# A change to a kernel

A Trainium2 kernel in Tile. Each change is traced through the code before it is run; then its result is given, and at the end why.

## The inputs

From the reference program:

~~~python
D_MODEL = 2048
BATCH = 1
SEQ = 256
DEPTH = 2
HEAD_DIM = 64
A_HEADS = 16
A_KV_HEADS = 2
A_REP = A_HEADS // A_KV_HEADS
A_WINDOW = 128
B_HEADS = 16
B_PATTERNS = ((128, 1), (512, 4), (2048, 16))
BLK = 128
NUM_BUCKETS = 32
REL_MAX_DISTANCE = 2048
N_ATTN_HEADS = A_HEADS + B_HEADS
A_WIDTH = A_HEADS * HEAD_DIM
A_KV_WIDTH = A_KV_HEADS * HEAD_DIM
B_WIDTH = B_HEADS * HEAD_DIM
EVEN_MIX = A_WIDTH + B_WIDTH
EVEN_IN = 2 * A_WIDTH + 2 * A_KV_WIDTH + 4 * B_WIDTH
C_WIDTH = 2 * D_MODEL
C_GROUPS = 16
C_GROUP_DIM = C_WIDTH // C_GROUPS
C_CHUNK = 128
C_IN = 3 * C_WIDTH
N_EVEN = (DEPTH + 1) // 2
N_ODD = DEPTH // 2
EPS = 1e-6
NEG = -1e30
SCALE = HEAD_DIM ** -0.5
kernel_name = 'hybrid_swa_dilated_sgu_trunk'
_first_inputs = setup_inputs
_drawn_inputs = setup_inputs
def setup_inputs(seed: int = 0) -> dict:
    key = jax.random.key(seed)
    ks = jax.random.split(key, 14)
    f32 = jnp.float32
    nrm = lambda k, shape, sc: jax.random.normal(k, shape, f32) * sc
    return {
        'x': nrm(ks[0], (BATCH, SEQ, D_MODEL), 1.0),
        'ev_ln_g': 1.0 + nrm(ks[1], (N_EVEN, D_MODEL), 0.01),
        'ev_w_in': nrm(ks[2], (N_EVEN, D_MODEL, EVEN_IN), D_MODEL ** -0.5),
        'ev_qk_g': 1.0 + nrm(ks[3], (N_EVEN, 4, HEAD_DIM), 0.01),
        'ev_sinks': nrm(ks[4], (N_EVEN, A_HEADS), 1.0),
        'ev_w_out': nrm(ks[5], (N_EVEN, EVEN_MIX, D_MODEL), EVEN_MIX ** -0.5),
        'od_ln_g': 1.0 + nrm(ks[6], (N_ODD, D_MODEL), 0.01),
        'od_w_in': nrm(ks[7], (N_ODD, D_MODEL, C_IN), D_MODEL ** -0.5),
        'od_v_g': 1.0 + nrm(ks[8], (N_ODD, C_WIDTH), 0.01),
        'od_w_s': nrm(ks[9], (N_ODD, C_GROUPS, C_CHUNK, C_CHUNK), C_CHUNK ** -0.5),
        'od_b_s': 1.0 + nrm(ks[10], (N_ODD, C_GROUPS, C_CHUNK), 0.01),
        'od_w_out': nrm(ks[11], (N_ODD, C_WIDTH, D_MODEL), C_WIDTH ** -0.5),
        'rel_bias': nrm(ks[12], (NUM_BUCKETS, N_ATTN_HEADS), 0.2),
    }
def setup_inputs(seed=0):
    import zlib
    import numpy as np
    out = dict(_first_inputs(seed))
    spreads = {}
    factors = {'ev_ln_g': 8.0,
     'ev_qk_g': 8.0,
     'ev_sinks': 7.087,
     'od_ln_g': 8.0,
     'od_v_g': 8.0,
     'od_b_s': 8.0}
    for name, (base, spread) in spreads.items():
        noise = np.random.default_rng([zlib.crc32(name.encode()), seed]).standard_normal(out[name].shape)
        drawn = base * np.exp(spread * noise) if base else spread * noise
        out[name] = __import__('jax').numpy.asarray(drawn.astype(out[name].dtype))
    for name, factor in factors.items():
        out[name] = (out[name] * factor).astype(out[name].dtype)
    return out
def setup_inputs(seed=0):
    import zlib
    import numpy as np
    out = dict(_drawn_inputs(seed))
    spreads = {}
    factors = {'ev_sinks': 4.726, 'od_ln_g': 3.608, 'od_v_g': 8.0, 'od_b_s': 7.08}
    for name, (base, spread) in spreads.items():
        noise = np.random.default_rng([zlib.crc32(name.encode()), seed]).standard_normal(out[name].shape)
        drawn = base * np.exp(spread * noise) if base else spread * noise
        out[name] = __import__('jax').numpy.asarray(drawn.astype(out[name].dtype))
    for name, factor in factors.items():
        out[name] = (out[name] * factor).astype(out[name].dtype)
    return out
~~~

## The kernel

This version passes the check below.

~~~python
from contextlib import ExitStack
import numpy as np
import concourse.bass as bass
import concourse.tile as tile
from concourse import mybir
from concourse._compat import with_exitstack
from concourse.masks import make_identity
F32 = mybir.dt.float32
F32R = mybir.dt.float32r
I32 = mybir.dt.int32
AF = mybir.ActivationFunctionType
ALU = mybir.AluOpType
AX = mybir.AxisListType
P = 128
S = 256
D = 2048
KT = D // P
DH = 64
EVEN_IN = 6400
CW = 4096
EPS = 1e-6
NEG = -1e30
SCALE = DH ** -0.5
NBUCKET = 32
MAXD = 2048
L1, L2, WAIT0, WQ, X0, XW = 3, 5, 20, 2, 4, 8
@with_exitstack
def trunk(ctx, tc, x, xT, ev_g, w_in0, w_kva, qk_g, sinks, w_out0, od_g, w_in1, v_g, w_sT, b_s,
          w_out1, bias, badd, tri, out):
    nc = tc.nc
    cons = ctx.enter_context(tc.tile_pool(name="cons", bufs=1))
    wpool = ctx.enter_context(tc.tile_pool(name="wpool", bufs=4))
    big = ctx.enter_context(tc.tile_pool(name="big", bufs=31))
    mid = ctx.enter_context(tc.tile_pool(name="mid", bufs=9))
    dram = ctx.enter_context(tc.tile_pool(name="dram", bufs=1, space=bass.MemoryType.DRAM))
    tiny = ctx.enter_context(tc.tile_pool(name="tiny", bufs=4))
    ps = ctx.enter_context(tc.tile_pool(name="ps", bufs=1, space=bass.MemoryType.PSUM))
    def c4(shape, name, dt=F32):
        return big.tile(shape, dt, tag="c4", name=name)
    def m2(shape, name):
        return mid.tile(shape, F32, tag="m2", name=name)
    uid = [0]
    def nm(s):
        uid[0] += 1
        return f"{s}{uid[0]}"
    banks = {"g": [0, 1, 2, 3], "s": [4, 5], "t": [6], "u": [7], "x": [5, 6], "m": [7],
             "p1": [0], "p5": [1], "p7": [2], "p6": [3], "p3": [4], "p2": [0], "p4": [3], "z": [1, 2, 4, 7]}
    turn = {}
    def psum(tag, bufs=1):
        n = turn[tag] = turn.get(tag, -1) + 1
        b = banks[tag][n % len(banks[tag])]
        return ps.tile([P, 512], F32, tag=f"b{b}", name=nm(tag))
    def rsqrt(xin, n, scale):
        a = tiny.tile([P, n], F32, tag=f"ra{n}", name=nm("ra"))
        nc.vector.tensor_scalar(a, xin, scale, EPS, op0=ALU.mult, op1=ALU.add)
        y = tiny.tile([P, n], F32, tag=f"ry{n}", name=nm("ry"))
        nc.vector.tensor_scalar(y.bitcast(I32), a.bitcast(I32), -0.5, float(0x5F3759DF),
                                op0=ALU.mult, op1=ALU.add)
        t = tiny.tile([P, n], F32, tag=f"rt{n}", name=nm("rt"))
        for _ in range(3):
            nc.vector.tensor_tensor(t, y, y, op=ALU.mult)
            nc.vector.scalar_tensor_tensor(t, t, -0.5, a, op0=ALU.mult, op1=ALU.mult)
            nc.vector.scalar_tensor_tensor(y, t, 1.5, y, op0=ALU.add, op1=ALU.mult)
        return y
    def wtile(w, kt, cw, fine=False):
        raw = wpool.tile([P, 2, 512], F32, tag="wraw", bufs=6, name=nm("wraw"))
        src = w[kt // 2].rearrange("p (k n) -> p k n", k=2)
        step = 1 if fine else 2
        for j in range(0, 2, step):
            nc.sync.dma_start(raw[:, j:j + step, :cw], src[:, j:j + step, :])
        hi = wpool.tile([P, 2, 512], F32R, tag="whi", name=nm("whi"))
        lo = wpool.tile([P, 2, 512], F32R, tag="wlo", name=nm("wlo"))
        for j in range(0, 2, step):
            js = slice(j, j + step)
            nc.scalar.copy(hi[:, js, :cw], raw[:, js, :cw])
            nc.vector.tensor_tensor(lo[:, js, :cw], raw[:, js, :cw], hi[:, js, :cw].bitcast(F32),
                                    op=ALU.subtract)
        return hi, lo
    def split(raw):
        hi = wpool.tile([P, 2, 512], F32R, tag="whi", name=nm("whi"))
        lo = wpool.tile([P, 2, 512], F32R, tag="wlo", name=nm("wlo"))
        nc.scalar.copy(hi, raw)
        nc.vector.tensor_tensor(lo, raw, hi.bitcast(F32), op=ALU.subtract)
        return hi, lo
    fillers = []
    def fill():
        while fillers:
            try:
                next(fillers[0])
                return
            except StopIteration:
                fillers.pop(0)
    def gemm(aT, nkt, w, cw, pre=None, last=None):
        tag = "z" if last else "g"
        acc = [(psum(tag), 0, 0, cw), (psum(tag), 1, 0, cw)]
        ends = {0: nkt - 1, 1: nkt - 3 if last else nkt - 1}
        for k0 in range(0, nkt, 2):
            if pre is not None:
                pre(k0)
            fine = pre is not None and k0 == 0
            whi, wlo = wtile(w, k0, cw, fine)
            if last and k0 == nkt - 2:
                last(acc.pop()[0])
                h = cw // 2
                acc += [(psum(tag), 1, 0, h), (psum(tag), 1, h, cw)]
            work = [(g, k) for g in acc for k in range(2)]
            if fine:
                work.sort(key=lambda t: t[1])
            for n, ((bank, tt, a, b), k) in enumerate(work):
                kt = k0 + k
                ah, al = aT(kt)
                sl = slice(tt * P, (tt + 1) * P)
                st, en = kt == 0, kt in (nkt - 1, ends[tt])
                if b - a < cw:
                    st = k == 0
                o = bank[:, :b - a]
                nc.tensor.matmul(o, ah[:, sl], whi[:, k, a:b], start=st, stop=False)
                nc.tensor.matmul(o, ah[:, sl], wlo[:, k, a:b], start=False, stop=False)
                nc.tensor.matmul(o, al[:, sl], whi[:, k, a:b], start=False, stop=en)
                if n % 2:
                    fill()
        return acc if last else [g[0] for g in acc]
    def quarter(aT, tt, odd):
        def get(j):
            h, l = aT(2 * j + odd)
            return h[:, tt * P:(tt + 1) * P], l[:, tt * P:(tt + 1) * P]
        return get
    def form(sT, f):
        def get(j):
            h, l = sT(j // 2)
            return h[:, f, j % 2, :], l[:, f, j % 2, :]
        return get
    def quarter_tile(w, c, k, b, name, pool=True):
        t = (c4([P, 2, 512], nm(name)) if pool else
             wpool.tile([P, 2, 512], F32, tag="wraw", bufs=6, name=nm(name)))
        eng = nc.gpsimd if pool else nc.sync
        eng.dma_start(t, w[c][b:b + 2, :, k * 512:(k + 1) * 512].rearrange("j p n -> p j n"))
        return t
    def product(bank, a, parts, s, start, stop):
        hi, lo = parts
        for r in range(2):
            ah, al = a(2 * s + r)
            nc.tensor.matmul(bank, ah, hi[:, r, :], start=start and r == 0, stop=False)
            nc.tensor.matmul(bank, ah, lo[:, r, :], start=False, stop=False)
            nc.tensor.matmul(bank, al, hi[:, r, :], start=False, stop=stop and r == 1)
        fill()
    def tiles(aT, singles):
        for w, c, kt0, nkt, take in singles:
            acc = [psum("x"), psum("x")]
            for k0 in range(kt0, kt0 + nkt, 2):
                whi, wlo = wtile(w[c], k0, 512)
                for tt in range(2):
                    for k in range(2):
                        ah, al = aT(k0 + k)
                        sl = slice(tt * P, (tt + 1) * P)
                        st, en = k0 + k == kt0, k0 + k == kt0 + nkt - 1
                        nc.tensor.matmul(acc[tt], ah[:, sl], whi[:, k, :], start=st, stop=False)
                        nc.tensor.matmul(acc[tt], ah[:, sl], wlo[:, k, :], start=False, stop=False)
                        nc.tensor.matmul(acc[tt], al[:, sl], whi[:, k, :], start=False, stop=en)
                    fill()
                last = k0 + 2 == kt0 + nkt
                if last:
                    take(c, acc)
                yield last
    def pair_first(aT, sT, w, c0, c1, blk, box):
        a = {"p1": quarter(aT, 0, 0), "p5": form(sT, 0), "p3": form(sT, 3), "p6": form(sT, 1),
             "p7": form(sT, 2)}
        bank = {}
        add = lambda o, i: nc.vector.tensor_tensor(o, o, i, op=ALU.add)
        def load(s):
            b = blk + 2 * s
            return (quarter_tile(w, c0, 0, b, "b11"), quarter_tile(w, c1, 0, b, "b12"),
                    quarter_tile(w, c1, 1, b, "b22"))
        nxt = load(0)
        yield
        for s in range(4):
            b11, b12, b22 = nxt
            box["t2"].append(b11)
            for p in ("p1", "p5", "p3", "p6", "p7"):
                if s == 0:
                    bank[p] = psum(p)
                if p == "p5":
                    add(b11, b12)
                elif p == "p6":
                    add(b11, b22)
                elif p == "p7":
                    add(b12, b22)
                raw = b22 if p == "p3" else b12 if p == "p7" else b11
                product(bank[p], a[p], split(raw), s, s == 0, s == 3)
                if s < 3 and p == "p3":
                    nxt = load(s + 1)
                if s == 3 and p == "p6":
                    p1, u2 = (m2([P, 512], nm(k)) for k in ("p1", "u2"))
                    nc.scalar.copy(p1, bank["p1"])
                    nc.vector.tensor_tensor(u2, p1, bank["p6"], op=ALU.subtract)
                    xs = m2([P, 512], nm("xs"))
                    nc.vector.tensor_tensor(xs, u2, bank["p5"], op=ALU.add)
                if s == 3 and p == "p7":
                    u3 = m2([P, 512], nm("u3"))
                    nc.vector.tensor_tensor(u3, u2, bank["p7"], op=ALU.add)
                    box["take_neg"](c1, (xs, xs), (bank["p3"], bank["p7"]))
                    box["sums"] = (p1, u3)
                yield
    def pair_rest(aT, w, c0, blk, box):
        a2, a4 = quarter(aT, 0, 1), quarter(aT, 1, 1)
        p2, p4 = psum("p2"), psum("p4")
        for s in range(4):
            t2 = box["t2"][s]
            b21 = quarter_tile(w, c0, 1, blk + 2 * s, "b21", False)
            product(p2, a2, split(b21), s, s == 0, s == 3)
            yield
            nc.vector.tensor_tensor(t2, t2, b21, op=ALU.add)
            product(p4, a4, split(t2), s, s == 0, s == 3)
            if s == 3:
                box["take2"](c0, box["sums"], (p2, p4))
            yield
    def mix(products, n, singles, m):
        done, hold = 0, 0
        for i in range(n):
            next(products)
            hold -= 1
            while done < (i + 1) * (m - 2) // n and hold <= 0:
                done += 1
                if next(singles):
                    hold = 2
        while done < m:
            done += 1
            next(singles)
    def pair_beside(aT, sT, w, c0, c1, kt0, singles, lead, n1, n2, take_neg, take2):
        box = {"t2": [], "take_neg": take_neg, "take2": take2}
        ch = tiles(aT, singles)
        at = lambda kt: aT(kt0 + kt)
        first = pair_first(at, sT, w, c0, c1, kt0 // 2, box)
        for i in range(lead):
            if i == 2:
                next(first)
            next(ch)
        mix(first, 20, ch, n1)
        mix(pair_rest(at, w, c0, kt0 // 2, box), 8, ch, n2)
        assert next(ch, None) is None
    wz = cons.tile([P, P], F32, name="wz")
    nc.vector.memset(wz, 0.0)
    wa = cons.tile([P, 1], F32, name="wa")
    nc.scalar.activation(wa, wz[:, 0:1], AF.Copy)
    warm = psum("t", 1)
    for _ in range(11):
        nc.tensor.matmul(warm[:, 0:P], wz, wz, start=True, stop=True)
    g0 = cons.tile([P, KT], F32, name="g0")
    nc.scalar.dma_start(g0, ev_g)
    ident = cons.tile([P, P], F32, name="ident")
    make_identity(nc, ident)
    hT = [None] * 4
    xTt = [None] * 4
    def load_hT(kt):
        q, r = divmod(kt, 4)
        if r == 0:
            hT[q] = (c4([P, 4, S], nm("hTh"), F32R), c4([P, 4, S], nm("hTl"), F32R))
            xTt[q] = c4([P, 4, S], nm("xT"))
        raw = xTt[q]
        nc.sync.dma_start(raw[:, r:r + 2, :],
                          xT[kt // 2].rearrange("p (k t) -> p k t", k=2))
        hi, lo = hT[q]
        for j in range(r, r + 2):
            gk = g0[:, 4 * q + j:4 * q + j + 1]
            nc.scalar.activation(hi[:, j, :], raw[:, j, :], AF.Copy, scale=gk)
            nc.vector.scalar_tensor_tensor(lo[:, j, :], raw[:, j, :], gk, hi[:, j, :].bitcast(F32),
                                           op0=ALU.mult, op1=ALU.subtract)
    def hTk(kt):
        hi, lo = hT[kt // 4]
        return hi[:, kt % 4, :], lo[:, kt % 4, :]
    ss0 = cons.tile([P, 2, 4], F32, name="ss0")
    def row_squares(tt, j):
        xp = xps.pop(0)
        nc.scalar.activation(xp, xp, AF.Square, accum_out=ss0[:, tt, j:j + 1])
    xps = []
    def load_x(tt):
        for j in range(4):
            xps.append(m2([P, 512], nm("xp")))
            nc.sync.dma_start(xps[-1], x[tt * P:(tt + 1) * P, j * 512:(j + 1) * 512])
    def row_rstd(ss, n, name):
        s2 = cons.tile([P, 2], F32, name=name + "s")
        nc.vector.tensor_reduce(s2, ss, axis=AX.X, op=ALU.add)
        r = rsqrt(s2, 2, 1.0 / n)
        keep = cons.tile([P, 2], F32, name=name)
        nc.vector.tensor_copy(keep, r)
        return keep
    def evac(acc, cw, func=AF.Copy, name="z", rs=None):
        z = c4([P, 2, 512], nm(name))
        for tt in range(2):
            nc.scalar.activation(z[:, tt, :cw], acc[tt][:, :cw], func, scale=rs[:, tt:tt + 1])
        return z
    def headnorm(z, nh):
        sq = c4([P, 2, 512], nm("sq"))
        w = nh * DH
        nc.gpsimd.tensor_tensor(sq[:, :, :w], z[:, :, :w], z[:, :, :w], op=ALU.mult)
        s = tiny.tile([P, 2 * nh], F32, tag=f"hs{nh}", name=nm("hs"))
        nc.vector.tensor_reduce(s.rearrange("p (t h) -> p t h", t=2),
                                sq[:, :, :w].rearrange("p t (h d) -> p t h d", d=DH),
                                axis=AX.X, op=ALU.add)
        r = rsqrt(s, 2 * nh, 1.0 / DH)
        return r
    def scaled(z, r, nh):
        w = nh * DH
        nc.gpsimd.tensor_tensor(
            z[:, :, :w].rearrange("p t (h d) -> p t h d", d=DH),
            z[:, :, :w].rearrange("p t (h d) -> p t h d", d=DH),
            r.rearrange("p (t h) -> p t h", t=2).unsqueeze(3).broadcast_to([P, 2, nh, DH]),
            op=ALU.mult)
    def pair_T(z, p0, n):
        tp = psum("t", 1)
        for j in range(n):
            for tt in range(2):
                nc.tensor.transpose(tp[:, j * 256 + tt * P:j * 256 + (tt + 1) * P],
                                    z[:, tt, (p0 + j) * P:(p0 + j + 1) * P], ident)
        return tp[:, :n * 256].rearrange("p (a t) -> p a t", a=n)
    def q_T(z, scale, box):
        q0 = c4([P, 4, P], nm("q0"))
        q1 = c4([P, 2, 4, P], nm("q1"), F32R)
        box.extend((q0, q1))
        for p0 in range(0, 4, 2):
            tp = pair_T(z, p0, 2)
            ps_ = slice(p0, p0 + 2)
            nc.scalar.activation(q1[:, 0, ps_, :], tp[:, :, P:2 * P], AF.Copy, scale=scale)
            nc.vector.scalar_tensor_tensor(q1[:, 1, ps_, :], tp[:, :, P:2 * P], scale,
                                           q1[:, 0, ps_, :].bitcast(F32),
                                           op0=ALU.mult, op1=ALU.subtract)
            nc.scalar.activation(q0[:, ps_, :], tp[:, :, 0:P], AF.Copy, scale=scale)
            yield
            yield
    def k_T(z, npair, box):
        k0 = c4([P, npair, P], nm("k0"))
        kh = c4([P, npair, S], nm("kh"), F32R)
        kl = c4([P, npair, S], nm("kl"), F32R)
        box.extend((k0, kh, kl))
        for p0 in range(0, npair, 2):
            tp = pair_T(z, p0, 2)
            ps_ = slice(p0, p0 + 2)
            nc.scalar.copy(kh[:, ps_, :], tp)
            nc.vector.tensor_tensor(kl[:, ps_, :], tp, kh[:, ps_, :].bitcast(F32), op=ALU.subtract)
            nc.scalar.copy(k0[:, ps_, :], tp[:, :, 0:P])
            yield
            yield
    def qk_norm(z):
        scaled(z, headnorm(z, 8), 8)
        return z
    def ka_norm(z):
        r = headnorm(z, 2)
        dup = c4([P, 2, 256], nm("kdup"))
        for j in range(2):
            nc.gpsimd.tensor_tensor(
                dup[:, :, j * 128:(j + 1) * 128].rearrange("p t (c d) -> p t c d", c=2),
                z[:, :, j * DH:(j + 1) * DH].unsqueeze(2).broadcast_to([P, 2, 2, DH]),
                r.rearrange("p (t h) -> p t h", t=2)[:, :, j:j + 1].unsqueeze(3)
                .broadcast_to([P, 2, 2, DH]),
                op=ALU.mult)
        return dup
    def bias_tile(mix, h):
        bt = c4([P, 4, 256], nm("bias"))
        nc.scalar.copy(bt, ba[:, mix:mix + 1, :].broadcast_to([P, 4, 256]))
        nc.gpsimd.dma_start(bt, bias[(mix * 16 + h) // 4].rearrange("p (h k) -> p h k", h=4),
                            accum_op=ALU.add)
        return bt
    def attention(mix, h0, first_bias, qTb, kTb, vfn, ydst):
        (q0, q1), (k0, kh, kl) = qTb, kTb
        bts = [first_bias, None]
        st = {}
        grp = {}
        def scores(i0):
            if i0 % 4 == 0:
                nmx = tiny.tile([P, 4, 2], F32, tag="nmx", name=nm("nmx"))
                mx = tiny.tile([P, 4, 2], F32, tag="mx", name=nm("mx"))
                l = tiny.tile([P, 4, 2], F32, tag="l", name=nm("l"))
                grp[i0 // 4] = (bts[i0 // 4], mx, nmx, l)
            bt, mx, nmx, l = grp[i0 // 4]
            pq = i0 // 2
            kp = (h0 + i0) // 8 if mix == 0 else pq
            sps = [psum("s", 2), psum("s", 2)]
            halves = [slice(0, 64), slice(64, 128)]
            for qpart, kpart, st_, en_ in ((0, kh, True, False), (0, kl, False, False),
                                           (1, kh, False, True)):
                for sp, half in zip(sps, halves):
                    nc.tensor.matmul(sp[:, 0:256], q1[half, qpart, pq, :], kpart[half, kp, :],
                                     start=st_, stop=en_)
            for sp, half in zip(sps, halves):
                nc.tensor.matmul(sp[:, 256:384], q0[half, pq, :], k0[half, kp, :],
                                 start=True, stop=True)
            for i, sp in zip((i0, i0 + 1), sps):
                h = h0 + i
                j = i % 4
                sb = m2([P, 384], nm("sb"))
                nc.vector.tensor_tensor_reduce(out=sb[:, 0:256], in0=sp[:, 0:256],
                                               in1=bt[:, j, :],
                                               scale=1.0, scalar=NEG, op0=ALU.add, op1=ALU.max,
                                               accum_out=mx[:, j, 1:2])
                nc.vector.tensor_tensor_reduce(out=sb[:, 256:384], in0=sp[:, 256:384],
                                               in1=bt[:, j, P:2 * P],
                                               scale=1.0, scalar=NEG, op0=ALU.add, op1=ALU.max,
                                               accum_out=mx[:, j, 0:1])
                if mix == 0:
                    nc.vector.tensor_scalar(nmx[:, j, :], mx[:, j, :], snk[:, h:h + 1], -1.0,
                                            op0=ALU.max, op1=ALU.mult)
                else:
                    nc.vector.tensor_scalar(nmx[:, j, :], mx[:, j, :], -1.0, None, op0=ALU.mult)
                pr = m2([P, 384], nm("pr"))
                nc.scalar.activation(pr[:, 0:256], sb[:, 0:256], AF.Exp, bias=nmx[:, j, 1:2],
                                     accum_out=l[:, j, 1:2])
                nc.scalar.activation(pr[:, 256:384], sb[:, 256:384], AF.Exp,
                                     bias=nmx[:, j, 0:1], accum_out=l[:, j, 0:1])
                st[i] = pr
        def ptrans(i):
            pr = st[i]
            tp = psum("t", 1)
            for b in range(3):
                nc.tensor.transpose(tp[:, b * P:(b + 1) * P], pr[:, b * P:(b + 1) * P], ident)
            pt = m2([P, 384], nm("pt"))
            nc.scalar.copy(pt, tp[:, 0:384])
            st[i] = pt
        ub = {}
        def pv(i):
            pt = st.pop(i)
            if i % 4 == 0:
                ub[0] = psum("u", 1)
            up = ub[0].rearrange("p (t h d) -> p t h d", t=2, d=DH)
            j = i % 4
            v0, v1 = vfn(i)
            nc.tensor.matmul(up[:, 0, j, :], pt[:, 256:384], v0, start=True, stop=True)
            nc.tensor.matmul(up[:, 1, j, :], pt[:, 0:128], v0, start=True, stop=False)
            nc.tensor.matmul(up[:, 1, j, :], pt[:, 128:256], v1, start=False, stop=True)
            if j == 3:
                _, mx, nmx, l = grp[i // 4]
                if mix == 0:
                    es = tiny.tile([P, 4, 2], F32, tag="es", name=nm("es"))
                    hh = h0 + i - 3
                    nc.vector.tensor_tensor(es, nmx,
                                            snk[:, hh:hh + 4].unsqueeze(2).broadcast_to([P, 4, 2]),
                                            op=ALU.add)
                    nc.scalar.activation(es, es, AF.Exp)
                    nc.vector.tensor_tensor(l, l, es, op=ALU.add)
                r = tiny.tile([P, 4, 2], F32, tag="rl", name=nm("rl"))
                nc.vector.reciprocal(r, l)
                yv = ydst.rearrange("p t (h d) -> p t h d", d=DH)[:, :, i - 3:i + 1, :]
                nc.vector.tensor_tensor(yv, up,
                                        r.rearrange("p h t -> p t h").unsqueeze(3)
                                        .broadcast_to([P, 2, 4, DH]), op=ALU.mult)
        for i in range(0, 8 + L2 + 1, 2):
            if i < 8:
                scores(i)
                if i == 0:
                    bts[1] = bias_tile(mix, h0 + 4)
            yield
            for k in (i, i + 1):
                if L1 <= k < 8 + L1:
                    ptrans(k - L1)
                if L2 <= k < 8 + L2:
                    pv(k - L2)
            yield
    def split_T(y, yT, q, tags):
        hi, lo = c4([P, 4, S], nm("yTh"), F32R), c4([P, 4, S], nm("yTl"), F32R)
        for p0 in range(0, 4, 2):
            tp = psum(*tags[(p0 // 2) % len(tags)])
            for j in range(2):
                for tt in range(2):
                    nc.tensor.transpose(tp[:, j * 256 + tt * P:j * 256 + (tt + 1) * P],
                                        y[:, tt, (p0 + j) * P:(p0 + j + 1) * P], ident)
            hs = hi[:, p0:p0 + 2, :].rearrange("p a t -> p (a t)")
            ls = lo[:, p0:p0 + 2, :].rearrange("p a t -> p (a t)")
            nc.scalar.copy(hs, tp)
            nc.vector.tensor_tensor(ls, tp, hs.bitcast(F32), op=ALU.subtract)
            if p0:
                yT[q] = (hi, lo)
            yield
            if len(tags) == 1:
                yield
    QA, GA, QB, KB, VB, GB = 0, 2, 4, 6, 8, 10
    yT0 = [None] * 4
    def gate_y(q, y, gate):
        nc.gpsimd.tensor_tensor(y, y, gate, op=ALU.mult)
        for _ in range(3):
            yield
        yield from split_T(y, yT0, q, [("t", 1)])
    in0 = lambda c, pre=None: gemm(hTk, KT, w_in0[c], 512, pre)
    acc = in0(QA, load_hT)
    box = []
    def first_evac():
        for _ in range(X0):
            yield
        for tt in range(2):
            load_x(tt)
            for _ in range(XW):
                yield
            for j in range(4):
                row_squares(tt, j)
                yield
        rs = row_rstd(ss0, D, "rstd0")
        box.append(rs)
        box.append(evac(acc, 512, rs=rs, name="qa"))
    fillers.append(first_evac())
    accq = in0(QA + 1)
    while len(box) < 2:
        fill()
    rs, zq = box
    zq1 = evac(accq, 512, rs=rs, name="qa")
    qk_norm(zq)
    acc1 = gemm(hTk, KT, w_kva, 256)
    qkg = cons.tile([P, 4], F32, name="qkg")
    nc.scalar.dma_start(qkg, qk_g)
    snk = cons.tile([P, 16], F32, name="snk")
    nc.scalar.dma_start(snk, sinks)
    ba = cons.tile([P, 2, 256], F32, name="ba")
    nc.scalar.dma_start(ba, badd.rearrange("m p k -> p m k"))
    gain = cons.tile([P, 2], F32, name="gain")
    for m in range(2):
        nc.vector.scalar_tensor_tensor(gain[:, m:m + 1], qkg[:, 2 * m:2 * m + 1], SCALE,
                                       qkg[:, 2 * m + 1:2 * m + 2], op0=ALU.mult, op1=ALU.mult)
    zkv = evac(acc1, 256, rs=rs, name="kva")
    dup = ka_norm(zkv)
    qk_norm(zq1)
    kTa = []
    ya = [None, None]
    yb = [None, None]
    def va(g):
        return lambda i: (zkv[:, 0, 128 + g * DH:128 + (g + 1) * DH],
                          zkv[:, 1, 128 + g * DH:128 + (g + 1) * DH])
    def attn_a(g, z):
        bt = bias_tile(0, 8 * g)
        if g == 0:
            for _ in range(WAIT0):
                yield
            yield from k_T(dup, 2, kTa)
        qTb = []
        yield from q_T(z, gain[:, 0:1], qTb)
        ya[g] = c4([P, 2, 512], nm("ya"))
        for _ in range(WQ):
            yield
        yield from attention(0, 8 * g, bt, qTb, kTa, va(g), ya[g])
    def attn_b(g, zq, zk, zv):
        bt = bias_tile(1, 8 * g)
        qTb, kTb = [], []
        yield from k_T(zk, 4, kTb)
        yield from q_T(zq, gain[:, 1:2], qTb)
        yb[g] = c4([P, 2, 512], nm("yb"))
        def vf(i):
            return zv[:, 0, i * DH:(i + 1) * DH], zv[:, 1, i * DH:(i + 1) * DH]
        for _ in range(WQ):
            yield
        yield from attention(1, 8 * g, bt, qTb, kTb, vf, yb[g])
    def gates(mix, g):
        base = GB if mix else GA
        gt = evac(in0(base + g), 512, AF.Silu, rs=rs, name="gt")
        def later():
            yield from gate_y(2 * mix + g, (yb if mix else ya)[g], gt)
        fillers.append(later())
    fillers.append(attn_a(0, zq))
    fillers.append(attn_a(1, zq1))
    gates(0, 0)
    gates(0, 1)
    for g in range(2):
        z = []
        for base in (KB, QB, VB):
            z.append(evac(in0(base + g), 512, rs=rs, name="zb"))
            if base != VB:
                qk_norm(z[-1])
        fillers.append(attn_b(g, z[1], z[0], z[2]))
    gates(1, 0)
    gates(1, 1)
    g1 = cons.tile([P, KT], F32, name="g1")
    nc.scalar.dma_start(g1, od_g)
    hT1 = [None] * 4
    ss1 = cons.tile([P, 2, 4], F32, name="ss1")
    def yTk(yT):
        def get(kt):
            while yT[kt // 4] is None:
                fill()
            return yT[kt // 4][0][:, kt % 4, :], yT[kt // 4][1][:, kt % 4, :]
        return get
    xq = [None] * 4
    xd = [[dram.tile([P, 512], F32, name=f"xd{q}{tt}") for tt in range(2)] for q in range(4)]
    def load_res(q):
        xq[q] = c4([P, 2, 512], nm("xq"))
        nc.gpsimd.dma_start(xq[q], x[:, q * 512:(q + 1) * 512].rearrange("(t p) n -> p t n", t=2))
    def resid(q, acc):
        for tt in range(2):
            xs = xq[q][:, tt, :]
            nc.vector.tensor_tensor(xs, acc[tt], xs, op=ALU.add)
            junk = m2([P, 512], nm("junk"))
            nc.scalar.activation(junk, xs, AF.Square, accum_out=ss1[:, tt, q:q + 1])
            nc.gpsimd.dma_start(xd[q][tt], xs)
    def res(q, tt):
        r = m2([P, 512], nm("res"))
        nc.gpsimd.dma_start(r, xd[q][tt])
        return r
    sT1 = [None] * 4
    def next_hT(q):
        hf = c4([P, 4, S], nm("hf"))
        for p0 in range(0, 4, 2):
            tp = psum("m")
            for j in range(2):
                for tt in range(2):
                    c = (p0 + j) * P
                    nc.tensor.transpose(tp[:, j * 256 + tt * P:j * 256 + (tt + 1) * P],
                                        xq[q][:, tt, c:c + P], ident)
            for j in range(2):
                kt = 4 * q + p0 + j
                nc.scalar.activation(hf[:, p0 + j, :], tp[:, j * 256:(j + 1) * 256], AF.Copy,
                                     scale=g1[:, kt:kt + 1])
            yield
        hi, lo = c4([P, 4, S], nm("hTh"), F32R), c4([P, 4, S], nm("hTl"), F32R)
        nc.scalar.copy(hi, hf)
        nc.vector.tensor_tensor(lo, hf, hi.bitcast(F32), op=ALU.subtract)
        hT1[q] = (hi, lo)
        yield
        sT1[q] = sums(hf)
    def sums(hf):
        e = hf.rearrange("p (j k) (t n) -> p j k t n", k=2, t=2)
        a11, a12, a21, a22 = (e[:, :, k, t, :] for t in range(2) for k in range(2))
        sf = c4([P, 4, 2, P], nm("sf"))
        tt = nc.vector.tensor_tensor
        tt(sf[:, 0], a22, a21, op=ALU.subtract)
        tt(sf[:, 1], sf[:, 0], a11, op=ALU.add)
        tt(sf[:, 2], a11, a21, op=ALU.subtract)
        tt(sf[:, 3], sf[:, 1], a12, op=ALU.subtract)
        sh, sl = c4([P, 4, 2, P], nm("sh"), F32R), c4([P, 4, 2, P], nm("sl"), F32R)
        nc.scalar.copy(sh, sf)
        nc.vector.tensor_tensor(sl, sf, sh.bitcast(F32), op=ALU.subtract)
        return sh, sl
    def sTk(sT):
        def get(q):
            while sT[q] is None:
                fill()
            return sT[q]
        return get
    load_res(0)
    for q in range(4):
        if q < 3:
            load_res(q + 1)
        acc = gemm(yTk(yT0), KT, w_out0[q], 512)
        resid(q, acc)
        fillers.append(next_hT(q))
    rs1 = row_rstd(ss1, D, "rstd1")
    trit = cons.tile([P, P], F32, name="trit")
    nc.scalar.dma_start(trit, tri)
    bst = cons.tile([P, 16], F32, name="bst")
    nc.scalar.dma_start(bst, b_s)
    nrs1 = cons.tile([P, 2], F32, name="nrs1")
    nc.vector.tensor_scalar(nrs1, rs1, -1.0, None, op0=ALU.mult)
    in1 = lambda c: gemm(yTk(hT1), KT, w_in1[c], 512)
    ssv = cons.tile([P, 2, 8], F32, name="ssv")
    vt = [None] * 8
    def have_v(c, v):
        c -= 8
        for tt in range(2):
            junk = m2([P, 512], nm("junk"))
            nc.scalar.activation(junk, v[:, tt, :], AF.Square, accum_out=ssv[:, tt, c:c + 1])
        gv = m2([P, 512], nm("gv"))
        nc.gpsimd.dma_start(gv, v_g[:, c * 512:(c + 1) * 512])
        nc.gpsimd.tensor_tensor(v, v, gv.unsqueeze(1).broadcast_to([P, 2, 512]), op=ALU.mult)
        vt[c] = v
    def take(c, acc):
        have_v(c, evac(acc, 512, AF.Gelu, rs=rs1, name="v"))
    def take_sums(c, ap, bank, scale):
        v = c4([P, 2, 512], nm("v"))
        for tt in range(2):
            nc.vector.tensor_tensor(v[:, tt, :], ap[tt], bank[tt], op=ALU.add)
            nc.scalar.activation(v[:, tt, :], v[:, tt, :], AF.Gelu, scale=scale[:, tt:tt + 1])
        have_v(c, v)
    take_neg = lambda *t: take_sums(*t, nrs1)
    take2 = lambda *t: take_sums(*t, rs1)
    pair_beside(yTk(hT1), sTk(sT1), w_in1, 8, 9, 0,
                [(w_in1, c, 0, KT, take) for c in (10, 11, 12, 13, 14)], 10, 20, 10, take_neg, take2)
    take(15, in1(15))
    ws = []
    for j in range(2):
        t = c4([P, 8, P], nm("ws"))
        nc.gpsimd.dma_start(t, w_sT[j].rearrange("s (g t) -> s g t", g=8))
        nc.gpsimd.tensor_tensor(t, t, trit.unsqueeze(1).broadcast_to([P, 8, P]), op=ALU.mult)
        wsh, wsl = c4([P, 8, P], nm("wsh"), F32R), c4([P, 8, P], nm("wsl"), F32R)
        nc.scalar.copy(wsh, t)
        nc.vector.tensor_tensor(wsl, t, wsh.bitcast(F32), op=ALU.subtract)
        ws.append((wsh, wsl))
    rsv = row_rstd(ssv, CW, "rstdv")
    yT1 = [None] * 8
    def sgu(c, u, gate):
        y = c4([P, 2, 512], nm("y"))
        vh, vl = c4([P, 2, 512], nm("vh"), F32R), c4([P, 2, 512], nm("vl"), F32R)
        for n in range(2):
            nc.scalar.activation(vh[:, n, :], vt[c][:, n, :], AF.Copy, scale=rsv[:, n:n + 1])
            nc.vector.scalar_tensor_tensor(vl[:, n, :], vt[c][:, n, :], rsv[:, n:n + 1],
                                           vh[:, n, :].bitcast(F32),
                                           op0=ALU.mult, op1=ALU.subtract)
        wsh, wsl = ws[c // 4]
        yield
        for gi in range(2):
            sp = psum("s", 2)
            o = sp.rearrange("p (n c) -> p n c", n=2)
            cs = slice(gi * 256, (gi + 1) * 256)
            g = (2 * c + gi) % 8
            nc.tensor.matmul(o, wsh[:, g, :], vh[:, :, cs], start=True, stop=False)
            nc.tensor.matmul(o, wsh[:, g, :], vl[:, :, cs], start=False, stop=False)
            nc.tensor.matmul(o, wsl[:, g, :], vh[:, :, cs], start=False, stop=True)
            nc.vector.scalar_tensor_tensor(y[:, :, cs], o, bst[:, 2 * c + gi:2 * c + gi + 1],
                                           u[:, :, cs], op0=ALU.add, op1=ALU.mult)
            yield
        while gate[0] is None:
            yield
        yield
        nc.gpsimd.tensor_tensor(y, y, gate[0], op=ALU.mult)
        yield
        yield
        yield from split_T(y, yT1, c, [("t", 1), ("u", 1)])
    for c in range(8):
        u = evac(in1(c), 512, AF.Gelu, rs=rs1, name="u")
        box = [None]
        fillers.append(sgu(c, u, box))
        acc = in1(16 + c)
        box[0] = evac(acc, 512, AF.Silu, rs=rs1, name="gt")
    def store(q, tt, a, b, o):
        nc.sync.dma_start(out[tt * P:(tt + 1) * P, q * 512 + a:q * 512 + b], o[:, :b - a])
    def put(q, acc):
        for tt in range(2):
            o = res(q, tt)
            nc.vector.tensor_tensor(o, acc[tt], o, op=ALU.add)
            store(q, tt, 0, 512, o)
    def whole(q, get, nkt, w, rs_):
        def most(bank):
            nc.vector.tensor_tensor(rs_[1], bank, rs_[1], op=ALU.add)
        for bank, tt, a, b in gemm(get, nkt, w, 512, last=most):
            o = m2([P, 512], nm("o"))
            nc.vector.tensor_tensor(o[:, :b - a], bank[:, :b - a], rs_[tt][:, a:b], op=ALU.add)
            store(q, tt, a, b, o)
    for q in range(3):
        put(q, gemm(yTk(yT1), 32, w_out1[q], 512))
    whole(3, yTk(yT1), 32, w_out1[3], [res(3, tt) for tt in range(2)])
def _bucket(dist):
    n = np.maximum(dist, 0)
    half = NBUCKET // 2
    large = half + (np.log(np.maximum(n, 1) / half) / np.log(MAXD / half) * (NBUCKET - half)).astype(np.int32)
    return np.where(n < half, n, np.minimum(large, NBUCKET - 1)).astype(np.int32)
def _tiles(w, cw):
    k, n = w.shape
    t = w.reshape(k // 256, 2, P, n // cw, cw).transpose(3, 0, 2, 1, 4)
    return np.ascontiguousarray(t).reshape(n // cw, k // 256, P, 2 * cw)
def _layout(x, ev_ln_g, ev_w_in, ev_qk_g, ev_sinks, ev_w_out, od_ln_g, od_w_in, od_v_g, od_w_s,
            od_b_s, od_w_out, rel_bias):
    c = np.ascontiguousarray
    x2 = np.asarray(x)[0]
    d = P + np.arange(P)[:, None] - np.arange(2 * P)[None, :]
    cnt = ((d >= 0) & (d <= 128)).astype(np.int64) + ((d >= 0) & (d % 4 == 0)) + ((d >= 0) & (d % 16 == 0))
    badd = np.full((2, P, 2 * P), NEG, np.float32)
    badd[0][(d >= 0) & (d <= 127)] = 0.0
    badd[1][cnt > 0] = np.log(cnt[cnt > 0]).astype(np.float32)
    s = np.arange(P)
    tri = (s[:, None] <= s[None, :]).astype(np.float32)
    qk = np.asarray(ev_qk_g)[0]
    w0 = np.asarray(ev_w_in)[0]
    bias = np.asarray(rel_bias).T[:, _bucket(d)]
    w_sT = np.asarray(od_w_s)[0].transpose(2, 0, 1)
    return {
        "x": c(x2),
        "xT": _tiles(x2.T, S)[0],
        "ev_g": c(np.asarray(ev_ln_g)[0].reshape(KT, P).T),
        "w_in0": _tiles(np.concatenate([w0[:, :1024], w0[:, 1280:]], axis=1), 512),
        "w_kva": _tiles(w0[:, 1024:1280], 256)[0],
        "qk_g": c(np.concatenate([qk, qk], axis=1).T),
        "sinks": c(np.broadcast_to(np.asarray(ev_sinks)[0][None], (P, 16))),
        "w_out0": _tiles(np.asarray(ev_w_out)[0], 512),
        "od_g": c(np.asarray(od_ln_g)[0].reshape(KT, P).T),
        "w_in1": _tiles(np.asarray(od_w_in)[0], 512),
        "v_g": c(np.broadcast_to(np.asarray(od_v_g)[0][None], (P, CW))),
        "w_sT": c(w_sT.reshape(P, 2, 1024).transpose(1, 0, 2)),
        "b_s": c(np.asarray(od_b_s)[0].T),
        "w_out1": _tiles(np.asarray(od_w_out)[0], 512),
        "bias": c(bias.reshape(8, 4, P, 256).transpose(0, 2, 1, 3)).reshape(8, P, 1024),
        "badd": badd,
        "tri": tri,
    }
def kernel(**inputs):
    import concourse.bacc as bacc
    from concourse.bass_utils import run_bass_kernel_spmd
    nc = bacc.Bacc("TRN2", target_bir_lowering=False, num_devices=1)
    arrays, args = {}, []
    for name, a in _layout(**inputs).items():
        arrays[f"in_{name}_dram"] = a
        args.append(nc.dram_tensor(f"in_{name}_dram", a.shape, mybir.dt.from_np(a.dtype),
                                   kind="ExternalInput").ap())
    args.append(nc.dram_tensor("out_0_dram", (S, D), F32, kind="ExternalOutput").ap())
    with tile.TileContext(nc) as tc:
        trunk(tc, *args)
    r = run_bass_kernel_spmd(nc, [arrays], core_ids=[0])
    return r.results[0]["out_0_dram"].reshape(1, S, D)
~~~

## The check

Each version is built for the chip and then run in the instruction-level simulator with its race detector on. The run must end, and the outputs must be finite and agree with the reference within bounds. A version can fail by a data race, a semaphore race, a deadlock, NaN or inf, wrong values, a read of memory that it has not written, or a refusal by the build. The simulator fills memory that was never written with NaN and refuses most reads of bytes that still belong to an earlier tile. Tile gives a tile its slot at its first write; tiles of one tag take their slots in the order in which the code first writes them, while other ready work may be reordered; a deadlock over slots is found when the kernel is built. The race detector takes semaphore waits and drains, with what follows from them, as order. Queue order serves between TensorE's matmuls and transposes, except in the row-tile case below; on another engine it does not order a compute instruction's write after an earlier compute instruction's read, whatever the distance. It also counts as data races, when nothing orders them, two engines on one PSUM bank and 32-partition quadrant, reads included; two matmuls from different row tiles of one tiling mode into one bank and quadrant; and two Pool instructions in which different Q7 cores both read or both write the same 16 partitions, the cores being counted from each operand's start partition. A wait on an engine's compute instruction covers its earlier compute instructions. Most reads of SBUF or PSUM bytes last written under another tensor's name are refused, padding included.

## Change 1, to the kernel above

~~~diff
--- before.py
+++ after.py
@@ -232,7 +232,7 @@
         at = lambda kt: aT(kt0 + kt)
         first = pair_first(at, sT, w, c0, c1, kt0 // 2, box)
         for i in range(lead):
-            if i == 2:
+            if i == 1:
                 next(first)
             next(ch)
         mix(first, 20, ch, n1)
@@ -720,6 +720,33 @@
             o = res(q, tt)
             nc.vector.tensor_tensor(o, acc[tt], o, op=ALU.add)
             store(q, tt, 0, 512, o)
+    sT2 = [None] * 4
+    xe = [[dram.tile([P, 512], F32, name=f"xe{q}{tt}") for tt in range(2)] for q in range(4)]
+    def half_sums(q):
+        while yT1[4 + q] is None:
+            yield
+        hi, lo = yT1[4 + q]
+        yf = c4([P, 4, S], nm("yf"))
+        nc.vector.tensor_tensor(yf, hi.bitcast(F32), lo.bitcast(F32), op=ALU.add)
+        yield
+        sT2[q] = sums(yf)
+        yield
+    def put_half(q, acc):
+        for tt in range(2):
+            o = res(q, tt)
+            nc.vector.tensor_tensor(o, acc[tt], o, op=ALU.add)
+            nc.gpsimd.dma_start(xe[q][tt], o)
+    def half_res(q, tt):
+        r = m2([P, 512], nm("half"))
+        nc.gpsimd.dma_start(r, xe[q][tt])
+        return r
+    def put_sums(q, ap, bank, op):
+        for tt in range(2):
+            r = half_res(q, tt)
+            o = m2([P, 512], nm("o"))
+            nc.vector.tensor_tensor(o, ap[tt], bank[tt], op=ALU.add)
+            nc.vector.tensor_tensor(o, r, o, op=op)
+            store(q, tt, 0, 512, o)
     def whole(q, get, nkt, w, rs_):
         def most(bank):
             nc.vector.tensor_tensor(rs_[1], bank, rs_[1], op=ALU.add)
@@ -727,9 +754,14 @@
             o = m2([P, 512], nm("o"))
             nc.vector.tensor_tensor(o[:, :b - a], bank[:, :b - a], rs_[tt][:, a:b], op=ALU.add)
             store(q, tt, a, b, o)
-    for q in range(3):
-        put(q, gemm(yTk(yT1), 32, w_out1[q], 512))
-    whole(3, yTk(yT1), 32, w_out1[3], [res(3, tt) for tt in range(2)])
+    for q in range(4):
+        fillers.append(half_sums(q))
+    put_half(3, gemm(yTk(yT1), KT, w_out1[3], 512))
+    pair_beside(yTk(yT1), sTk(sT2), w_out1, 0, 1, KT,
+                [(w_out1, q, 0, KT, put_half) for q in (1, 0)] + [(w_out1, 2, 0, 32, put)],
+                2, 20, 10, lambda *t: put_sums(*t, ALU.subtract), lambda *t: put_sums(*t, ALU.add))
+    whole(3, lambda kt: yTk(yT1)(KT + kt), KT, w_out1[3][KT // 2:],
+          [half_res(3, tt) for tt in range(2)])
 def _bucket(dist):
     n = np.maximum(dist, 0)
     half = NBUCKET // 2
~~~

### Trace

1. The hunks in order.
 - Hunk 1: in `pair_beside`, `next(first)` moves from lead step 2 to lead step 1. This touches the order of `c4` first writes and applies to both calls.
 - Hunk 2: adds `sT2`, eight DRAM tiles `xe`, and `half_sums`, `put_half`, `half_res`, `put_sums`. They use tags `c4` and `m2`, and the gpsimd and sync queues.
 - Hunk 3: the output GEMM becomes four parts. These are a half-K `gemm` for q=3, a `pair_beside` on columns 0 and 1 over kt 16..31, singles for 1, 0 and 2, and `whole` over kt 16..31. Banks are 0-3 (`g`), 0-4 (`p*`), 5 and 6 (`x`), and 1, 2, 4, 7 (`z`).

2. Hunk 1, first call (lead 10). Does an earlier load break slots? The first `next(first)` only runs `load(0)`, which makes b11, b12, b22; `form` and `quarter` are closures. At i=0 the two `fill()` calls trace `hf` and its transposes in `next_hT(3)`. The three loads now precede hi, lo, sf, sh, sl. Live `c4` tiles at worst: hT1 6, sT1 6, yT0 8, xq[3], hf = 22. Adding 3, then 2, then 3 gives 30, under 31. Closed.

3. Step counts in the second call. `tiles` yields 8 for q=1, 8 for q=0 and 16 for q=2, which is 32; lead 2 + 20 + 10 = 32, so `assert next(ch, None) is None` holds. `pair_first` yields 1 + 20 times. Lead i=1 takes the first and `mix` takes 20, so step s=3, p7 runs. With the old `i == 2` and a lead of 2 that first yield would have been consumed in `mix`; the change to 1 fits. `pair_rest` yields 8.

4. Indices. `at` gives kt 16..31, and `blk` = 8. `quarter_tile` takes b = 8, 10, 12, 14, so `w[c][14:16]` is the last slice of 16. `form` asks sT(j//2) for j = 0..7, that is sT2[0..3], built from yT1[4..7], matching kt 16..31. `tiles` uses absolute kt 0..15 for columns 1 and 0, and 0..31 for column 2. `w_out1[3][KT // 2:]` has 8 slices, indexed by kt//2 = 0..7.

5. Does the algebra keep its sign? In the first use, `take_neg` scales `xs + bank` by `nrs1 = -rs1`, so the sum is minus the product. Here `nc.vector.tensor_tensor(o, r, o, op=op)` with subtract gives half − (−C) = half + C for column 1. Column 0 was scaled by +rs1 and now uses add. `sums(yf)` sees the same [P, 4, S] layout as `hf`, and yf = hi + lo restores the values to near fp32. Closed; rounding growth is like that of the first pair.

6. Who sets yT1[4..7] and sT2 before use? After the last gate is set, `put_half(3, gemm(...))` offers 8 × 2 = 16 fills. `sgu(7)` needs five yields: after the gate test, after the multiply, one more, and two in `split_T`. Fill 6 pops it and traces yf for q=0, fill 7 its `sums`. The four `half_sums` end at fill 13. So no `t` or `u` bank request (6, 7) falls inside the pair, where `x` holds 5 and 6. `sTk` never finds None.

7. `c4` slots in the second pair. yT1 holds 16 and sT2 holds 8, so 24. `load(0)` gives 27. `load(1)` gives 30. At `load(2)` the live ones are b11(0), b11(1), b12(1), b22(1), and the two tiles of sT2[0] are past their last reader, so 26 + 3 = 29. At `load(3)`: b11(0..2), b12(2), b22(2) with yT1 and the four tiles of sT2[2..3] make 25, and +3 = 28, under 31. yT1[0..3] cannot go, because at i=12 only about 12 singles steps are traced and column 2 still needs them.

8. Following b22(3). By the count it need not wait for b12(2) or b22(2), but suppose it did. Their last readers are `add(b12, b22)` and the `split` of p7 at s=2. Those need b12(2), b22(2), `whi`/`wlo` slots and banks 3 and 2. No `c4` first write lies between b22(3) and them in code order, and none reads b22(3). The singles traced between need only `wraw`, `whi`, `wlo` and yT1. `put_half(0)`, with its gpsimd DMAs, comes at singles step 16, later than p7 of s=2. So even then other ready work would release b12(2) and the load would proceed: a delay, with no cycle. `pair_rest` takes b21 from `wraw`, not `c4`.

9. PSUM. The pair's accumulators sit in 0, 1, 4, 3, 2, the singles in 5 and 6. p2 and p4 reuse 0 and 3 after p1 is copied and p6 read. `z` starts at 1, 2 after p5 and p7 are read by vector, then 4 and 7. All are tiles of tags `b0`..`b7`, so releases give waits. In `put_sums`, `ap[tt]` is SBUF and `bank[tt]` PSUM: one PSUM input, legal.

10. `whole` with nkt=16: ends = {0: 15, 1: 13}. At k0=14 the tt=1 bank, closed at kt 13, is added into `rs_[1]`, and two fresh half banks start with `st = k == 0` and stop at kt 15. Every term kt 0..15 is counted once per half.

11. DRAM tiles. Each xe tile has its own `name`, as the xd tiles do. xe[3] is written by `put_half(3)`, xe[1] at singles step 8, xe[0] at step 16. The read of xe[1] comes at i=19, when at least 17 steps are traced: 18·19//20 = 17 plus lead 2, less at most a small hold. Column 1's `take` is long past. xe[0] is read in the last rest step, xe[3] in `whole`. The Trainium skill's DMA page says a DMA reading what another wrote must wait on its semaphore; Tile traces the tile's write and read and places that wait. xe[2] is never written or read; column 2 goes through `put` from xd. Nothing reads it, so it is harmless.

12. `m2`, 9 slots. At s=3: p1, u2, xs, u3, then r, o, r, o = 8. u2 and xs are released after their readers, while p1 and u3 stay until `take2`. Each r and o is freed by vector or by its store, neither of which waits on a later m2 tile. In `whole`, two residuals stay plus `o` tiles. No cycle. Does `put_half` overwrite `o` before the DMA leaves? Each `o` is a fresh tile, released after the DMA.

13. Weighing. No race, unwritten read or wrong index was found. The riskiest new access is taken to be the first write of b22(3), against 31 `c4` slots. It closes because 28 live tiles fit, and even if it waited, `add(b12, b22)` and the p7 `split` of s=2 would free a slot without needing it. The remaining doubts are the scheduler's handling of the slots and the rounding of the second Strassen-like product. The forecast is a pass.

Verdict before the run: it passes the check (chance of passing: 86 in 100).

### Result

The version passed the check.

## Why change 1 passed

A near version deadlocked:

~~~text
DeadlockException: Deadlock detected!
Tile t1615_8033 (needed by I-8034, InstMatmult from kernel.py::463) is waiting for a slot of tag 'b6' of pool 'ps' (bufs=1); all of that tag's slots are held by x1606_7993.
Tile wraw1711_8471 (needed by I-8472, InstDMACopy from kernel.py::70) is waiting for a slot of tag 'wraw' of pool 'wpool' (bufs=6); all of that tag's slots are held by wraw1666_8264, wraw1675_8299, wraw1681_8329, wraw1687_8359, wraw1692_8387, wraw1697_8416.
If the tiles on a line above must be live at the same time, raise bufs= for their tag or give some of them another tag.
  line 817, in kernel: with tile.TileContext(nc) as tc:
~~~

From that version to this one:

~~~diff
--- before.py
+++ after.py
@@ -233,5 +233,5 @@
         first = pair_first(at, sT, w, c0, c1, kt0 // 2, box)
         for i in range(lead):
-            if i == 2:
+            if i == 1:
                 next(first)
             next(ch)
@@ -757,7 +757,8 @@
     for q in range(4):
         fillers.append(half_sums(q))
+    put_half(3, gemm(yTk(yT1), KT, w_out1[3], 512))
     pair_beside(yTk(yT1), sTk(sT2), w_out1, 0, 1, KT,
-                [(w_out1, 2, 0, 32, put)] + [(w_out1, q, 0, KT, put_half) for q in (1, 0, 3)],
-                10, 20, 10, lambda *t: put_sums(*t, ALU.subtract), lambda *t: put_sums(*t, ALU.add))
+                [(w_out1, q, 0, KT, put_half) for q in (1, 0)] + [(w_out1, 2, 0, 32, put)],
+                2, 20, 10, lambda *t: put_sums(*t, ALU.subtract), lambda *t: put_sums(*t, ALU.add))
     whole(3, lambda kt: yTk(yT1)(KT + kt), KT, w_out1[3][KT // 2:],
           [half_res(3, tt) for tt in range(2)])
~~~

The weak place is the join between the last `sgu` filler and `pair_beside`. When the output stage starts, `sgu(7)` has not run `split_T`. That filler takes `("t", 1)`, bank 6, and `("u", 1)`, bank 7, while the singles' `x` accumulators occupy banks 5 and 6.

The near version began with `[(w_out1, 2, 0, 32, put)]`. `x1606_7993` held `b6` before the filler's transposes were traced. The fourth fill, in the second singles step, asks for `t1615_8033`. The `nm` counter identifies it as the first `split_T` bank of `sgu(7)`: after `x1606`, two singles steps name six weight tiles (1607 to 1612), and `split_T` names hi and lo (1613 and 1614) before its `t` tile, 1615. The message gives an `InstMatmult` as the instruction that needs it, which fits a transpose. That `x` tile is released only after its matmuls of kt 28 to 31, which read `yT1[7]`, and `yT1[7]` comes from those transposes. This is a cycle. The six held `wraw` tiles are weights queued behind it.

Here `put_half(3, gemm(yTk(yT1), KT, w_out1[3], 512))` runs first. It accumulates in two of the `g` banks 0 to 3, reads only kt 0 to 15, and gives 16 fills. `split_T` needs the fourth and fifth, and all `half_sums` are traced by the thirteenth. The 32-tile column now comes last. The deciding rule is in the code and the message: an accumulator must not hold a bank that a producer of its own later operands needs.

On a chip. No chip run of this version is shown, and a pass in the simulator leaves that open.

The trace in hindsight. The forecast was right. Step 6 decided it: it counted the fills and concluded that no `t` or `u` request falls inside the pair. Step 13 named b22(3) as the riskiest access, whereas the near run broke on bank 6, which step 6 had already closed. The pass settles for this build that the `c4` slots of steps 7 and 8 give no deadlock and that the rounding doubt of steps 5 and 13 stays within bounds. For the wait that it supposed, step 8 leaned on other ready work going ahead of a tile waiting for its slot, which the stated scheduling rule allows.

To carry over. When a GEMM is moved next to generator fillers, list the PSUM banks the unfinished fillers will still request. Check that no open accumulator holds one of them while its later matmuls read what those fillers produce.
